# MLP up-projection on an interleaved hi/lo activation tile: wider moving operand, one PSUM bank per feature chunk, and a new squared-ReLU evacuation

A Trainium2 kernel in Tile, reviewed for correctness before it was run.

## The reference

~~~python
import math
import jax, jax.numpy as jnp
from jax import lax
import numpy as np
D_MODEL = 1024
BATCH = 1
SEQ = 256
DEPTH = 1
HEAD_DIM = 64
N_HEADS = D_MODEL // HEAD_DIM
N_HEADS_A = N_HEADS // 2
N_HEADS_B = N_HEADS - N_HEADS_A
WIDTH_A = N_HEADS_A * HEAD_DIM
WIDTH_B = N_HEADS_B * HEAD_DIM
DILATED_PAIRS = ((128, 1), (512, 4), (2048, 16))
MOBA_BLOCK = 256
MOBA_TOPK = 3
MOBA_QUERY_CHUNK = 16
D_FF = 4 * D_MODEL
PLE_DIM = 256
EPS = 1e-6
kernel_name = 'hybrid_dilated_moba_block'
def alibi_slopes(n):
    return jnp.asarray(np.array([2.0 ** (-8.0 * (i + 1) / n) for i in range(n)], dtype=np.float32))
def rmsnorm(x, g):
    xf = x.astype(jnp.float32)
    y = xf * lax.rsqrt(jnp.mean(xf * xf, axis=-1, keepdims=True) + EPS)
    return (y * g.astype(jnp.float32)).astype(x.dtype)
def dilated_branch(q, k, v, slopes, window, dilation):
    b, h, s, hd = q.shape
    nk = window // dilation
    c = nk
    span = dilation * c
    s_pad = -(-s // span) * span
    L = s_pad // dilation
    nc = L // c
    def to_sub(t):
        t = jnp.pad(t, ((0, 0), (0, 0), (0, s_pad - s), (0, 0))).reshape(b, h, L, dilation, hd)
        return jnp.swapaxes(t, 2, 3).reshape(b, h, dilation, nc, c, hd)
    def with_prev(t):
        prev = jnp.pad(t[:, :, :, :-1], ((0, 0), (0, 0), (0, 0), (1, 0), (0, 0), (0, 0)))
        return jnp.concatenate([prev, t], axis=4)
    qs, ks, vs = to_sub(q), to_sub(k), to_sub(v)
    kk, vv = with_prev(ks), with_prev(vs)
    scores = jnp.einsum('bhrnqd,bhrnkd->bhrnqk', qs, kk,
                        preferred_element_type=jnp.float32) * (hd ** -0.5)
    qi = jnp.arange(c)[:, None]
    ki = jnp.arange(2 * c)[None, :]
    m = c + qi - ki
    key_sub = jnp.arange(nc)[:, None, None] * c + ki[None] - c
    valid = (m >= 0) & (m <= nk) & (key_sub >= 0)
    bias = -slopes[None, :, None, None, None, None] * (m * dilation).astype(jnp.float32)
    scores = jnp.where(valid, scores + bias, -jnp.inf)
    lse = jax.nn.logsumexp(scores, axis=-1)
    probs = jnp.exp(scores - lse[..., None])
    out = jnp.einsum('bhrnqk,bhrnkd->bhrnqd', probs, vv, preferred_element_type=jnp.float32)
    def from_sub(t):
        rest = t.shape[5:]
        t = jnp.swapaxes(t.reshape((b, h, dilation, L) + rest), 2, 3)
        return t.reshape((b, h, s_pad) + rest)[:, :, :s]
    return from_sub(out), from_sub(lse)
def dilated_mixture(q, k, v, slopes):
    outs, lses = [], []
    for window, dilation in DILATED_PAIRS:
        o, l = dilated_branch(q, k, v, slopes, window, dilation)
        outs.append(o)
        lses.append(l)
    w = jax.nn.softmax(jnp.stack(lses, 0), axis=0)
    return jnp.sum(w[..., None] * jnp.stack(outs, 0), axis=0)
def moba_attention(q, k, v, slopes):
    b, h, s, hd = q.shape
    bs = MOBA_BLOCK
    s_pad = -(-s // bs) * bs
    nblk = s_pad // bs
    pad = ((0, 0), (0, 0), (0, s_pad - s), (0, 0))
    q, k, v = jnp.pad(q, pad), jnp.pad(k, pad), jnp.pad(v, pad)
    kb = k.reshape(b, h, nblk, bs, hd)
    vb = v.reshape(b, h, nblk, bs, hd)
    kmean = jnp.mean(kb.astype(jnp.float32), axis=3)
    pos = jnp.arange(s_pad)
    own = pos // bs
    gate = jnp.einsum('bhsd,bhnd->bhsn', q.astype(jnp.float32), kmean)
    past = jnp.arange(nblk)[None, :] < own[:, None]
    gate = jnp.where(past, gate, -jnp.inf)
    ksel = min(MOBA_TOPK, nblk)
    _, top_idx = lax.top_k(gate, ksel)
    top_valid = top_idx < own[:, None]
    own_b = jnp.broadcast_to(own[None, None, :, None], (b, h, s_pad, 1)).astype(top_idx.dtype)
    sel = jnp.concatenate([top_idx, own_b], axis=-1)
    sel_valid = jnp.concatenate([top_valid, jnp.ones((b, h, s_pad, 1), dtype=bool)], axis=-1)
    nsel = ksel + 1
    qc = MOBA_QUERY_CHUNK
    nq = s_pad // qc
    scale = hd ** -0.5
    bi = jnp.arange(b)[:, None, None, None]
    hi = jnp.arange(h)[None, :, None, None]
    def chunkify(t):
        t = t.reshape((b, h, nq, qc) + t.shape[3:])
        return jnp.moveaxis(t, 2, 0)
    def step(args):
        q_c, sel_c, val_c, pos_c = args
        kg = kb[bi, hi, sel_c]
        vg = vb[bi, hi, sel_c]
        sc = jnp.einsum('bhqd,bhqjkd->bhqjk', q_c, kg,
                        preferred_element_type=jnp.float32) * scale
        key_pos = sel_c[..., None] * bs + jnp.arange(bs)
        dist = pos_c[None, None, :, None, None] - key_pos
        mask = val_c[..., None] & (dist >= 0)
        sc = jnp.where(mask, sc - slopes[None, :, None, None, None] * dist.astype(jnp.float32), -jnp.inf)
        pr = jax.nn.softmax(sc.reshape(b, h, qc, nsel * bs), axis=-1).reshape(b, h, qc, nsel, bs)
        return jnp.einsum('bhqjk,bhqjkd->bhqd', pr, vg, preferred_element_type=jnp.float32)
    out = lax.map(step, (chunkify(q), chunkify(sel), chunkify(sel_valid), pos.reshape(nq, qc)))
    out = jnp.moveaxis(out, 0, 2).reshape(b, h, s_pad, hd)
    return out[:, :, :s]
def split_heads(t, nh):
    b, s, _ = t.shape
    t = t.reshape(b, s, 3, nh, HEAD_DIM).transpose(2, 0, 3, 1, 4)
    return t[0], t[1], t[2]
def merge_heads(t):
    b, h, s, hd = t.shape
    return t.transpose(0, 2, 1, 3).reshape(b, s, h * hd)
def setup_inputs(seed: int = 0) -> dict:
    key = jax.random.key(seed)
    ks = jax.random.split(key, 16)
    f32 = jnp.float32
    def nrm(k, shape, fan_in):
        return jax.random.normal(k, shape, f32) * fan_in ** -0.5
    def gain(k, shape):
        return 1.0 + 0.02 * jax.random.normal(k, shape, f32)
    return {
        'x': jax.random.normal(ks[0], (BATCH, SEQ, D_MODEL), f32),
        'p': jax.random.normal(ks[1], (DEPTH, BATCH, SEQ, PLE_DIM), f32),
        'g_attn': gain(ks[2], (DEPTH, D_MODEL)),
        'w_in': nrm(ks[3], (DEPTH, D_MODEL, 3 * D_MODEL), D_MODEL),
        'g_out_a': gain(ks[4], (DEPTH, WIDTH_A)),
        'g_out_b': gain(ks[5], (DEPTH, WIDTH_B)),
        'w_out': nrm(ks[6], (DEPTH, D_MODEL, D_MODEL), D_MODEL),
        'g_mlp': gain(ks[7], (DEPTH, D_MODEL)),
        'w_up': nrm(ks[8], (DEPTH, D_MODEL, D_FF), D_MODEL),
        'w_down': nrm(ks[9], (DEPTH, D_FF, D_MODEL), D_FF),
        'g_ple': gain(ks[10], (DEPTH, D_MODEL)),
        'w_ple_gate': nrm(ks[11], (DEPTH, D_MODEL, D_MODEL), D_MODEL),
        'b_ple_gate': 0.02 * jax.random.normal(ks[12], (DEPTH, D_MODEL), f32),
        'w_ple_proj': nrm(ks[13], (DEPTH, PLE_DIM, D_MODEL), PLE_DIM),
        'g_final': gain(ks[14], (D_MODEL,)),
    }
def reference(x, p, g_attn, w_in, g_out_a, g_out_b, w_out, g_mlp, w_up, w_down,
              g_ple, w_ple_gate, b_ple_gate, w_ple_proj, g_final):
    slopes = alibi_slopes(N_HEADS)
    slopes_a = slopes[0::2]
    slopes_b = slopes[1::2]
    h = x
    for i in range(DEPTH):
        hn = rmsnorm(h, g_attn[i])
        qkv = hn @ w_in[i]
        qa, ka, va = split_heads(qkv[..., :3 * WIDTH_A], N_HEADS_A)
        qb, kb, vb = split_heads(qkv[..., 3 * WIDTH_A:], N_HEADS_B)
        ya = rmsnorm(merge_heads(dilated_mixture(qa, ka, va, slopes_a)), g_out_a[i])
        yb = rmsnorm(merge_heads(moba_attention(qb, kb, vb, slopes_b)), g_out_b[i])
        y = jnp.concatenate([ya, yb], axis=-1).astype(h.dtype) @ w_out[i]
        h = h + y
        hn = rmsnorm(h, g_mlp[i])
        h = h + jnp.square(jax.nn.relu(hn @ w_up[i])) @ w_down[i]
        gate = jax.nn.sigmoid(rmsnorm(h, g_ple[i]) @ w_ple_gate[i] + b_ple_gate[i])
        h = h + gate * (p[i] @ w_ple_proj[i])
    return rmsnorm(h, g_final)
_first_inputs = setup_inputs
def setup_inputs(seed=0):
    import zlib
    import numpy as np
    out = dict(_first_inputs(seed))
    spreads = {}
    factors = {'g_attn': 2.684,
     'g_out_a': 5.787,
     'g_out_b': 5.429,
     'g_mlp': 3.915,
     'g_ple': 8.0,
     'b_ple_gate': 8.0,
     'g_final': 2.894}
    for name, (base, spread) in spreads.items():
        noise = np.random.default_rng([zlib.crc32(name.encode()), seed]).standard_normal(out[name].shape)
        drawn = base * np.exp(spread * noise) if base else spread * noise
        out[name] = __import__('jax').numpy.asarray(drawn.astype(out[name].dtype))
    for name, factor in factors.items():
        out[name] = (out[name] * factor).astype(out[name].dtype)
    return out
_narrow_inputs = setup_inputs
def setup_inputs(seed=0):
    out = dict(_narrow_inputs(seed))
    wider = {'g_out_a': 3.97, 'g_out_b': 4.04, 'g_ple': 12.0, 'b_ple_gate': 12.0, 'g_final': 3.25}
    for name, times in wider.items():
        mean = out[name].mean()
        out[name] = (mean + times * (out[name] - mean)).astype(out[name].dtype)
    return out
_drawn_inputs = setup_inputs
def setup_inputs(seed=0):
    import zlib
    import numpy as np
    out = dict(_drawn_inputs(seed))
    spreads = {}
    factors = {}
    for name, (base, spread) in spreads.items():
        noise = np.random.default_rng([zlib.crc32(name.encode()), seed]).standard_normal(out[name].shape)
        drawn = base * np.exp(spread * noise) if base else spread * noise
        out[name] = __import__('jax').numpy.asarray(drawn.astype(out[name].dtype))
    for name, factor in factors.items():
        out[name] = (out[name] * factor).astype(out[name].dtype)
    return out
~~~

## The kernel before

This version passed the check below.

~~~python
import math
from contextlib import ExitStack
import numpy as np
import concourse.bass as bass
import concourse.tile as tile
from concourse import mybir
from concourse._compat import with_exitstack
F32 = mybir.dt.float32
F32R = mybir.dt.float32r
BF16 = mybir.dt.bfloat16
AF = mybir.ActivationFunctionType
ALU = mybir.AluOpType
PSUM = bass.MemoryType.PSUM
P = 128
S = 256
DM = 1024
KT = DM // P
HD = 64
NH = 16
NPAIR = 4
DFF = 4096
EPS = 1e-6
BIG = 1e30
SLOPES = [float(np.float32(2.0 ** (-8.0 * (i + 1) / NH))) for i in range(NH)]
WARM = 30
@with_exitstack
def block_kernel(ctx: ExitStack, tc: tile.TileContext, a: dict):
    nc = tc.nc
    outer = ctx.enter_context(tc.tile_pool(name="outer", bufs=1))
    wraw = ctx.enter_context(tc.tile_pool(name="wraw", bufs=4))
    wspl = ctx.enter_context(tc.tile_pool(name="wspl", bufs=4))
    psum = ctx.enter_context(tc.tile_pool(name="psum", bufs=8, space=PSUM))
    n_ps = [0]
    def bank():
        n_ps[0] += 1
        return psum.tile([P, 512], F32, tag="ps", name=f"ps{n_ps[0]}")
    head = outer.tile([P, 4 * KT + S], F32, name="head")
    gv = head[:, : 4 * KT].rearrange("p (g k) -> p g k", k=KT)
    class Slab:
        def __init__(self, src, nk, g=None, k0=0):
            self.src, self.nk, self.cols, self.g, self.k0 = src, nk, 2048 // nk, g, k0
        def load(self):
            self.raw = wraw.tile([P, self.nk, self.cols], F32, tag="raw", name="raw")
            nc.sync.dma_start(self.raw, self.src)
        def pieces(self):
            out = []
            n = self.nk if self.g is not None else 2
            raw = hi = lo = None
            for i in range(n):
                def piece(i=i, cols=slice(None)):
                    if i == 0 and not cols.start:
                        self.hi = wspl.tile([P, self.nk, self.cols], F32R, tag="hi", name="hi")
                        self.lo = wspl.tile([P, self.nk, self.cols], F32R, tag="lo", name="lo")
                    if self.g is not None:
                        r, h, l = (t[:, i, cols] for t in (self.raw, self.hi, self.lo))
                        sc = gv[:, self.g, self.k0 + i : self.k0 + i + 1]
                        nc.scalar.activation(h, r, AF.Copy, scale=sc)
                        nc.vector.scalar_tensor_tensor(
                            l, r, sc, h.bitcast(F32), op0=ALU.mult, op1=ALU.subtract)
                    else:
                        w = 2048 // n
                        sl = slice(i * w, (i + 1) * w)
                        r, h, l = (t.rearrange("p k c -> p (k c)")[:, sl]
                                   for t in (self.raw, self.hi, self.lo))
                        nc.scalar.activation(h, r, AF.Copy)
                        nc.vector.tensor_tensor(l, r, h.bitcast(F32), op=ALU.subtract)
                out.append(piece)
            return out
    class Unit:
        def __init__(self, slabs, steps, inserts=None, n=None, idle=0):
            self.slabs, self.steps, self.inserts, self.n, self.idle = slabs, steps, inserts or {}, n, idle
    later = []
    first = []
    def defer(n, f):
        later.append([n, f])
    def tick():
        for e in list(later):
            e[0] -= 1
            if e[0] <= 0:
                later.remove(e)
                e[1]()
    def run_units(units):
        first_loads()
        v, qk = ([p for s in slabs_in[u] for p in s.pieces()] for u in range(2))
        for k in range(KT):
            if k in (0, 1, 2, 4):
                x_split(k, k + (1 if k < 2 else 2))
            for col in halves if k == 0 else [slice(None)]:
                v[k](cols=col)
            qk[k]()
            if k == 4:
                x_split(6, 8)
            if k:
                x_squares({1: range(2), 2: range(2, 4), 4: range(4, 6), 5: range(6, 8)}.get(k, ()))
        for i, u in enumerate(units):
            for s in units[i + 2].slabs if i + 2 < len(units) else []:
                s.load()
            todo = [p for s in (units[i + 1].slabs if i + 1 < len(units) else []) for p in s.pieces()]
            made = 0
            ins = dict(u.inserts)
            for f in ins.pop(0, []):
                f()
            for j, step in enumerate(u.steps()):
                want = min(len(todo), math.ceil(len(todo) * max(j + 1 - u.idle, 0) / (0.8 * (u.n - u.idle))))
                while made < want:
                    with ExitStack() as es:
                        for i in first:
                            es.enter_context(tc.issue_after(i.ins))
                        todo[made]()
                    made += 1
                with tc.issue_after(last_mm[0].ins):
                    for f in ins.pop(j + 1, []):
                        f()
                    tick()
            for j in sorted(ins):
                for f in ins[j]:
                    f()
            while made < len(todo):
                todo[made]()
                made += 1
    def mm3(ps, lhs, rhs, start, stop):
        nc.tensor.matmul(ps, lhs[0], rhs[0], start=start, stop=False)
        nc.tensor.matmul(ps, lhs[0], rhs[1], start=False, stop=False)
        last_mm[0] = nc.tensor.matmul(ps, lhs[1], rhs[0], start=False, stop=stop)
    last_mm = [None]
    warm = outer.tile([P, P], BF16, name="warm")
    nc.vector.memset(warm, 0.0)
    wps = bank()
    for _ in range(WARM):
        nc.tensor.matmul(wps[:, :P], warm, warm, start=True, stop=True)
    def act_pair(name):
        hi = outer.tile([P, KT, S], F32R, tag="aThi", name=name + "hi")
        lo = outer.tile([P, KT, S], F32R, tag="aTlo", name=name + "lo")
        return hi, lo
    h_sb = outer.tile([P, 2, DM], F32, name="h_sb")
    stat = outer.tile([P, 64], F32, name="stat")
    mhalf = outer.tile([P, 2], F32, name="mhalf")
    nc.vector.memset(mhalf, -0.5)
    n_stat = [0]
    def st(n=1):
        c = n_stat[0]
        n_stat[0] += n
        return stat[:, c : c + n]
    def rstd_of(sums, n, width):
        ms, r = st(n), st(n)
        nc.vector.tensor_scalar(ms, sums, 1.0 / width, EPS, op0=ALU.mult, op1=ALU.add)
        nc.gpsimd.tensor_tensor(r, ms, mhalf[:, :n], op=ALU.pow)
        return r
    attn_pool = tc.tile_pool(name="attn", bufs=1)
    ap = attn_pool.__enter__()
    win = a["w_in"]
    slabs_in = [[Slab(win[u, :, 4 * i : 4 * i + 4], 4, g=0, k0=4 * i) for i in range(2)]
                for u in range(6)]
    xT = ap.tile([P, KT, S], F32, tag="xy", name="xT")
    aT = act_pair("x")
    x_rows = lambda k0, k1: xT[:, k0:k1] if k0 else head[:, 4 * KT :].unsqueeze(1)
    for s in slabs_in[0] + slabs_in[1]:
        s.raw = wraw.tile([P, 4, 512], F32, tag="raw", name="raw")
        s.load = lambda: None
    nc.scalar.copy(stat[:, 63:], mhalf[:, :1])
    nc.sync.dma_start(head, a["head"])
    halves = [slice(0, 256), slice(256, 512)]
    def block_load(u, k0, k1, col=slice(0, 512)):
        s, r = slabs_in[u][k0 // 4], slice(k0 % 4, (k1 - 1) % 4 + 1)
        nc.sync.dma_start(s.raw[:, r, col], s.src[:, r, col])
    def x_load(k0, k1):
        nc.sync.dma_start(xT[:, k0:k1], a["xT"][:, k0:k1])
    for col in halves:
        block_load(0, 0, 1, col)
    block_load(1, 0, 1)
    x_load(1, 2)
    for u in range(2):
        block_load(u, 1, 2)
    x_load(2, 4)
    for k in (2, 3):
        for u in range(2):
            block_load(u, k, k + 1)
    x_load(4, 8)
    for k in (4, 6):
        for u in range(2):
            block_load(u, k, k + 2)
    def x_split(k0, k1):
        x, hi, lo = x_rows(k0, k1), aT[0][:, k0:k1], aT[1][:, k0:k1]
        nc.scalar.activation(hi, x, AF.Copy)
        nc.vector.tensor_tensor(lo, x, hi.bitcast(F32), op=ALU.subtract)
    consts = ap.tile([P, 3 * S], F32, name="consts")
    ident = outer.tile([P, P], F32, name="ident")
    dist_a, logc, dist_b = (consts[:, i * S : (i + 1) * S] for i in range(3))
    def first_loads():
        nc.sync.dma_start(ident, a["consts"][:, 3 * S :])
        slabs_in[2][0].load()
        nc.sync.dma_start(consts[:, : 2 * S], a["consts"][:, : 2 * S])
        slabs_in[2][1].load()
    def late_loads():
        nc.sync.dma_start(consts[:, 2 * S :], a["consts"][:, 2 * S : 3 * S])
        nc.sync.dma_start(h_sb, a["x"])
    ones = outer.tile([P, P], F32, name="ones")
    nc.vector.memset(ones, 1.0)
    rb = ap.tile([P, S], F32, name="rb")
    xr = {}
    xsq = ap.tile([P, S], F32, name="xsq")
    def x_squares(ks):
        for k in ks:
            x = x_rows(k, k + 1)[:, 0]
            if k == 0:
                nc.scalar.activation(xsq, x, AF.Square)
            else:
                sq = ap.tile([P, S], F32, tag="sq", name="sq", bufs=2)
                nc.scalar.activation(sq, x, AF.Square)
                nc.vector.tensor_tensor(xsq, xsq, sq, op=ALU.add)
    def sum_tokens(sums):
        ps = bank()
        for t in range(2):
            nc.tensor.matmul(ps[:, t : t + 1], sums[:, t * P : (t + 1) * P], ones[:, :1], start=True, stop=True)
        return ps[:, :2]
    def x_stats():
        xr["r"] = rstd_of(sum_tokens(xsq), 2, DM)
        diag = ap.tile([P, 2, P], F32, name="diag")
        for t in range(2):
            iv = nc.vector.tensor_scalar(diag[:, t], ident, xr["r"][:, t : t + 1], None, op0=ALU.mult)
        xr["diag"] = diag
        first[:] = [iv]
    def x_bcast():
        ps = bank()
        for t in range(2):
            nc.tensor.matmul(ps[:, t * P : (t + 1) * P], ones, xr["diag"][:, t], start=True, stop=True)
        first[:] = [nc.vector.tensor_copy(rb, ps[:, :S])]
    pr = {}
    vt = {}
    yT = [[ap.tile([P, NPAIR, S], F32R, name=f"y0{n}") for n in ("hi", "lo")]]
    ysum = [ap.tile([P, S], F32, name=f"ysum{g}") for g in range(2)]
    def evac_qk(g, j, ps_q, ps_k):
        d = pr[g, j] = {}
        q = ap.tile([P, S], F32, tag="q", name="q", bufs=2)
        k = ap.tile([P, S], F32, tag="k", name="k", bufs=2)
        nc.vector.tensor_tensor(q, ps_q[:, :S], rb, op=ALU.mult)
        nc.vector.scalar_tensor_tensor(k, ps_k[:, :S], -(HD ** -0.5), rb, op0=ALU.mult, op1=ALU.mult)
        d["q"] = qh, ql = [ap.tile([P, S], F32R, tag=f"q{n}", name="q", bufs=2) for n in ("hi", "lo")]
        d["k"] = kh, kl = [ap.tile([P, S], F32R, tag=f"k{n}", name="k", bufs=3) for n in ("hi", "lo")]
        nc.scalar.activation(qh, q, AF.Copy)
        nc.vector.tensor_tensor(ql, q, qh.bitcast(F32), op=ALU.subtract)
        ia = nc.scalar.activation(kh, k, AF.Copy)
        iv = nc.vector.tensor_tensor(kl, k, kh.bitcast(F32), op=ALU.subtract)
        first[:] = [ia, iv]
    biases = {}
    def make_bias(g, j):
        bias = biases[g, j] = ap.tile([P, 2, S], F32, tag="bias", name="bias", bufs=2)
        for h in range(2):
            head = 2 * j + h
            sl = SLOPES[2 * head + g]
            nc.gpsimd.tensor_scalar(bias[:, h], dist_b if g else dist_a, sl, 1.0, op0=ALU.mult, op1=ALU.mult)
            if g == 0:
                nc.gpsimd.tensor_tensor(bias[:, h], bias[:, h], logc, op=ALU.subtract)
    def scores(g, j):
        d = pr[g, j]
        ps = [bank(), bank()]
        for c, w, q0 in ((0, S, P), (S, P, 0)):
            for i, (a_, b_) in enumerate(((0, 0), (0, 1), (1, 0))):
                for h in range(2):
                    r = slice(h * HD, (h + 1) * HD)
                    last_mm[0] = nc.tensor.matmul(ps[h][:, c : c + w], d["q"][a_][r, q0 : q0 + P], d["k"][b_][r, :w],
                                                  start=i == 0, stop=i == 2)
        sc = ap.tile([P, 2, 3 * P], F32, tag="sc", name="sc", bufs=2)
        pb = d["p"] = ap.tile([P, 2, 3 * P], F32, tag="pb", name="pb", bufs=2)
        nm = ap.tile([P, 3, 4], F32, tag="nm", name="nm", bufs=3)
        for h in range(2):
            nc.vector.tensor_tensor_reduce(
                sc[:, h, P:], ps[h][:, :S], biases[g, j][:, h], 1.0, 3e38,
                op0=ALU.add, op1=ALU.min, accum_out=nm[:, 0, 2 * h : 2 * h + 1])
            nc.vector.tensor_tensor_reduce(
                sc[:, h, :P], ps[h][:, S : S + P], biases[g, j][:, h, P:], 1.0, 3e38,
                op0=ALU.add, op1=ALU.min, accum_out=nm[:, 0, 2 * h + 1 : 2 * h + 2])
        for h in range(2):
            for i, sl in ((0, slice(P, 3 * P)), (1, slice(0, P))):
                c = slice(2 * h + i, 2 * h + i + 1)
                nc.scalar.activation(pb[:, h, sl], sc[:, h, sl], AF.Exp, bias=nm[:, 0, c], scale=-1.0,
                                     accum_out=nm[:, 1, c])
        nc.vector.reciprocal(nm[:, 2], nm[:, 1])
        for h in range(2):
            for i, sl in ((0, slice(P, 3 * P)), (1, slice(0, P))):
                c = slice(2 * h + i, 2 * h + i + 1)
                nc.gpsimd.tensor_scalar(pb[:, h, sl], pb[:, h, sl], nm[:, 2, c], 1.0,
                                        op0=ALU.mult, op1=ALU.mult)
    def turn(g, j):
        d = pr[g, j]
        d["pT"] = []
        for h in range(2):
            ps = bank()
            for c in range(3):
                nc.tensor.transpose(ps[:, c * P : (c + 1) * P], d["p"][:, h, c * P : (c + 1) * P], ident)
            pT = ap.tile([P, 3 * P], F32, tag="pT", name="pT", bufs=8)
            (nc.scalar.copy if h else nc.vector.tensor_copy)(pT, ps[:, : 3 * P])
            d["pT"].append(pT)
    def values(g, j):
        d = pr[g, j]
        ps = bank()
        v = vt[g]
        for h in range(2):
            cols = slice((2 * j + h) * HD, (2 * j + h + 1) * HD)
            o = ps[h * HD : (h + 1) * HD]
            nc.tensor.matmul(o[:, :S], v[:, 0, cols], d["pT"][h][:, :S], start=True, stop=False)
            nc.tensor.matmul(o[:, P:S], v[:, 1, cols], d["pT"][h][:, S:], start=False, stop=True)
        yh, yl = yT[g]
        nc.scalar.activation(yh[:, j], ps[:, :S], AF.Copy)
        nc.vector.tensor_tensor(yl[:, j], ps[:, :S], yh[:, j].bitcast(F32), op=ALU.subtract)
        if j == 0:
            nc.scalar.activation(ysum[g], ps[:, :S], AF.Square)
        else:
            sq = ap.tile([P, S], F32, tag="sq", name="sq", bufs=2)
            nc.scalar.activation(sq, ps[:, :S], AF.Square)
            nc.gpsimd.tensor_tensor(ysum[g], ysum[g], sq, op=ALU.add)
    yr = {}
    def y_stats(g):
        if g == 0:
            y1 = ap.tile([P, 2, NPAIR, S], F32R, tag="xy", name="y1")
            yT.append([y1[:, 0], y1[:, 1]])
        yr[g] = rstd_of(sum_tokens(ysum[g]), 2, NPAIR * P)
    def qk_steps(u, g, j0):
        def steps():
            sl = slabs_in[u]
            tiles = {}
            def one(c, k):
                if k == 0:
                    tiles[c] = bank()
                s = sl[k // 4]
                col = slice(c * P, (c + 1) * P)
                mm3(tiles[c][:, :S], (s.hi[:, k % 4, col], s.lo[:, k % 4, col]), (aT[0][:, k], aT[1][:, k]),
                    k == 0, k == KT - 1)
            for j in range(2):
                for k in range(KT):
                    for c in (2 * j, 2 * j + 1):
                        one(c, k)
                        if k == KT - 1 and c % 2:
                            qk_ps[g, j0 + j] = tiles[c - 1], tiles[c]
                        yield
        return steps
    qk_ps = {}
    held = {}
    def v_evac(g):
        for t in range(2):
            ia = nc.scalar.activation(vt[g][:, t], held[g][t], AF.Copy, scale=xr["r"][:, t : t + 1])
        first.append(ia)
    def v_step(u, g, k, t):
        if k == t == 0:
            vt[g] = ap.tile([P, 2, 512], F32, tag="vt", name="vt", bufs=2)
            held[g] = [bank() for _ in range(2)]
        s = slabs_in[u][k // 4]
        tok = slice(t * P, (t + 1) * P)
        mm3(held[g][t], (aT[0][:, k, tok], aT[1][:, k, tok]), (s.hi[:, k % 4], s.lo[:, k % 4]),
            k == 0, k == KT - 1)
    def v_steps(u, g):
        def steps():
            for k in range(KT):
                for t in range(2):
                    v_step(u, g, k, t)
                    yield
        return steps
    def first_steps():
        tiles = []
        for k in range(KT):
            if k == 0:
                vt[0] = ap.tile([P, 2, 512], F32, tag="vt", name="vt", bufs=2)
                held[0] = [bank() for _ in range(2)]
                s = slabs_in[0][0]
                for col in halves:
                    for t in range(2):
                        tok = slice(t * P, (t + 1) * P)
                        mm3(held[0][t][:, col], (aT[0][:, 0, tok], aT[1][:, 0, tok]),
                            (s.hi[:, 0, col], s.lo[:, 0, col]), not col.start, False)
                yield
                yield
            else:
                for t in range(2):
                    v_step(0, 0, k, t)
                    yield
            s = slabs_in[1][k // 4]
            for c in range(4):
                if k == 0:
                    tiles.append(bank())
                col = slice(c * P, (c + 1) * P)
                mm3(tiles[c][:, :S], (s.hi[:, k % 4, col], s.lo[:, k % 4, col]), (aT[0][:, k], aT[1][:, k]),
                    k == 0, k == KT - 1)
                if k == KT - 1 and c % 2:
                    qk_ps[0, c // 2] = tiles[c - 1], tiles[c]
                yield
    E_ = lambda g, j: (lambda: evac_qk(g, j, *qk_ps[g, j]))
    B_ = lambda g, j: (lambda: make_bias(g, j))
    S_ = lambda g, j: (lambda: scores(g, j))
    T_ = lambda g, j: (lambda: turn(g, j))
    V_ = lambda g, j: (lambda: values(g, j))
    Y_ = lambda g: (lambda: y_stats(g))
    VE = lambda g: (lambda: v_evac(g))
    units = [
        Unit(slabs_in[0] + slabs_in[1], first_steps,
             {33: [x_stats], 42: [x_bcast], 46: [VE(0), B_(0, 0)], 48: [E_(0, 0)]}, 60, 33),
        Unit(slabs_in[2], qk_steps(2, 0, 2),
             {3: [E_(0, 1)], 8: [S_(0, 0), B_(0, 1), late_loads], 16: [E_(0, 2)], 22: [S_(0, 1), B_(0, 2)],
              24: [T_(0, 0)], 30: [V_(0, 0)]}, 32),
        Unit(slabs_in[3], qk_steps(3, 1, 0),
             {0: [E_(0, 3)], 5: [S_(0, 2), B_(0, 3)], 7: [T_(0, 1)], 13: [V_(0, 1)], 16: [E_(1, 0)],
              18: [S_(0, 3), B_(1, 0)], 20: [T_(0, 2)], 26: [V_(0, 2)], 30: [S_(1, 0), B_(1, 1)]}, 32),
        Unit(slabs_in[4], qk_steps(4, 1, 2),
             {0: [E_(1, 1), T_(0, 3)], 6: [V_(0, 3)], 11: [S_(1, 1), B_(1, 2)], 13: [T_(1, 0)], 16: [E_(1, 2)],
              20: [Y_(0)], 25: [S_(1, 2), B_(1, 3)], 27: [T_(1, 1)]}, 32),
        Unit(slabs_in[5], v_steps(5, 1),
             {0: [E_(1, 3)], 6: [S_(1, 3)], 8: [T_(1, 2)], 14: [T_(1, 3)]}, 16),
    ]
    slabs_out = [Slab(a["w_out"][i], 2, g=1, k0=2 * i) for i in range(4)]
    hsum = st(4)
    def o_steps(g):
        def steps():
            for i, (t, n) in enumerate(((0, 0), (1, 0), (0, 1), (1, 1))):
                ps = bank()
                for k in range(NPAIR):
                    s = slabs_out[2 * g + k // 2]
                    tok, col = slice(t * P, (t + 1) * P), slice(n * 512, (n + 1) * 512)
                    mm3(ps, (yT[g][0][:, k, tok], yT[g][1][:, k, tok]),
                        (s.hi[:, k % 2, col], s.lo[:, k % 2, col]), k == 0, k == NPAIR - 1)
                    yield
                nc.vector.scalar_tensor_tensor(
                    h_sb[:, t, col], ps, yr[g][:, t : t + 1], h_sb[:, t, col],
                    op0=ALU.mult, op1=ALU.add)
                if g:
                    defer(4 if i < 3 else 7, lambda t=t, n=n: (to_features(aT2, t, n), row_sum(hsum, t, n)))
        return steps
    def to_features(dst, t, n):
        ps = bank()
        for c in range(4):
            nc.tensor.transpose(ps[:, c * P : (c + 1) * P],
                                h_sb[:, t, (4 * n + c) * P : (4 * n + c + 1) * P], ident)
        v = ps.rearrange("p (c t) -> p c t", t=P)
        o = [d[:, 4 * n : 4 * n + 4, t * P : (t + 1) * P] for d in dst]
        nc.scalar.activation(o[0], v, AF.Copy)
        nc.vector.tensor_tensor(o[1], v, o[0].bitcast(F32), op=ALU.subtract)
    def row_sum(dst, t, n):
        junk = outer.tile([P, 512], F32, tag="junk2", name="junk2", bufs=1)
        nc.scalar.activation(junk, h_sb[:, t, n * 512 : (n + 1) * 512], AF.Square,
                             accum_out=dst[:, 2 * t + n : 2 * t + n + 1])
    def rstd_h(sums):
        s2 = st(2)
        v = sums.rearrange("p (t n) -> p t n", n=2)
        nc.vector.tensor_tensor(s2, v[:, :, 0], v[:, :, 1], op=ALU.add)
        return rstd_of(s2, 2, DM)
    state = {}
    def alloc_aT2():
        state["aT2"] = act_pair("h")
    class Lazy:
        def __init__(self, name): self.name = name
        def __getitem__(self, i): return state[self.name][i]
        def __iter__(self): return iter(state[self.name])
    aT2 = Lazy("aT2")
    units += [
        Unit(slabs_out[:2], o_steps(0),
             {0: [VE(1)], 2: [V_(1, 0)], 3: [V_(1, 1)], 4: [V_(1, 2)], 5: [V_(1, 3)], 11: [Y_(1)]}, 16),
        Unit(slabs_out[2:], o_steps(1), {0: [alloc_aT2]}, 16),
    ]
    NU = DFF // 512
    slabs_up = [[Slab(a["w_up"][u, :, 4 * i : 4 * i + 4], 4, g=2, k0=4 * i) for i in range(2)] for u in range(NU)]
    slabs_dn = [[Slab(a["w_down"][2 * u + i], 2) for i in range(2)] for u in range(NU)]
    slab_ple = Slab(a["w_ple"], 2)
    slabs_gt = [[Slab(a["w_gate"][n, :, 4 * i : 4 * i + 4], 4, g=3, k0=4 * i) for i in range(2)] for n in range(2)]
    mp = {}
    uT = {}
    def open_mlp():
        attn_pool.__exit__(None, None, None)
        mp["p"] = ctx.enter_context(tc.tile_pool(name="mlp", bufs=1))
        m = mp["p"]
        mp["ple"] = m.tile([P, 2, DM], F32, name="ple")
        mp["bg"] = m.tile([P, 2, DM], F32, name="bg")
        nc.sync.dma_start(mp["bg"], bass.AP(tensor=a["bg"].tensor, offset=a["bg"].offset, ap=[[0, P], [DM, 2], [1, DM]]))
        pT = m.tile([P, 2, S], F32, name="pTin")
        nc.sync.dma_start(pT, a["pT"])
        mp["p2"] = [m.tile([P, 2, S], F32R, name=f"p2{i}") for i in range(2)]
        nc.scalar.activation(mp["p2"][0], pT, AF.Copy)
        nc.vector.tensor_tensor(mp["p2"][1], pT, mp["p2"][0].bitcast(F32), op=ALU.subtract)
    def act(u, q, ps, c):
        m = mp["p"]
        w = c * S
        r = m.tile([P, w], F32, tag=f"r{c}", name="r", bufs=2)
        nc.scalar.activation(r, ps[:, :w], AF.Relu)
        sq = m.tile([P, w], F32, tag=f"sq{c}", name="sq", bufs=2)
        nc.gpsimd.tensor_tensor(sq, r, r, op=ALU.mult)
        o = [t.rearrange("p c s -> p (c s)")[:, q * S : q * S + w] for t in uT[u]]
        nc.scalar.activation(o[0], sq, AF.Copy)
        nc.vector.tensor_tensor(o[1], sq, o[0].bitcast(F32), op=ALU.subtract)
    def up_steps(u):
        def steps():
            if u == 0:
                open_mlp()
            uT[u] = [mp["p"].tile([P, 4, S], F32R, tag=f"u{n}", name="u", bufs=3) for n in ("hi", "lo")]
            def one(ps, c, k):
                s = slabs_up[u][k // 4]
                col = slice(c * P, (c + 1) * P)
                mm3(ps, (s.hi[:, k % 4, col], s.lo[:, k % 4, col]), (aT2[0][:, k], aT2[1][:, k]), k == 0, k == KT - 1)
            if u == 0:
                b = [bank() for _ in range(4)]
                for kk in range(2):
                    for c in range(4):
                        for k in range(4 * kk, 4 * kk + 4):
                            one(b[c][:, :S], c, k)
                            yield
                        if kk:
                            act(u, c, b[c], 1)
            else:
                for cc in range(2):
                    ps = bank()
                    for c in (2 * cc, 2 * cc + 1):
                        for k in range(KT):
                            one(ps[:, (c % 2) * S : (c % 2 + 1) * S], c, k)
                            yield
                    act(u, 2 * cc, ps, 2)
        return steps
    dn = {}
    gsum = st(4)
    def r2_stats():
        r = rstd_h(hsum)
        r2 = st(2)
        nc.vector.tensor_tensor(r2, r, r, op=ALU.mult)
        dn["r2"] = r2
    def dn_steps(u):
        def steps():
            if u == 0:
                dn["ps"] = {(t, n): bank() for t in range(2) for n in range(2)}
            def one(t, n, c):
                s = slabs_dn[u][c // 2]
                tok, col = slice(t * P, (t + 1) * P), slice(n * 512, (n + 1) * 512)
                mm3(dn["ps"][t, n], (uT[u][0][:, c, tok], uT[u][1][:, c, tok]),
                    (s.hi[:, c % 2, col], s.lo[:, c % 2, col]), u == 0 and c == 0, u == NU - 1 and c == 3)
            if u < NU - 1:
                for c in range(4):
                    for t in range(2):
                        for n in range(2):
                            one(t, n, c)
                            yield
                return
            state["aT2"] = act_pair("g")
            for t in range(2):
                for n in range(2):
                    for c in range(4):
                        one(t, n, c)
                        yield
                    col = slice(n * 512, (n + 1) * 512)
                    nc.vector.scalar_tensor_tensor(h_sb[:, t, col], dn["ps"][t, n], dn["r2"][:, t : t + 1],
                                                   h_sb[:, t, col], op0=ALU.mult, op1=ALU.add)
                    defer(3, lambda t=t, n=n: (to_features(aT2, t, n), row_sum(gsum, t, n)))
        return steps
    def ple_steps():
        for t in range(2):
            for n in range(2):
                ps = bank()
                tok, col = slice(t * P, (t + 1) * P), slice(n * 512, (n + 1) * 512)
                for k in range(2):
                    mm3(ps, (mp["p2"][0][:, k, tok], mp["p2"][1][:, k, tok]),
                        (slab_ple.hi[:, k, col], slab_ple.lo[:, k, col]), k == 0, k == 1)
                    yield
                nc.scalar.copy(mp["ple"][:, t, col], ps)
    fin = {}
    osum = [st(8), st(8)]
    PIECES = [[(0, 512), (512, 512)], [(0, 256), (256, 256), (512, 256), (768, 256)]]
    ORDER = [[(0, 0), (1, 0)], [(0, 1), (1, 1), (1, 2), (1, 3)]]
    def gate_unit(n):
        def steps():
            for t, i in ORDER[n]:
                c, w = PIECES[t][i]
                ps = bank()[:, :w]
                tok, col = slice(t * P, (t + 1) * P), slice(c % 512, c % 512 + w)
                for k in range(KT):
                    s = slabs_gt[c // 512][k // 4]
                    mm3(ps, (aT2[0][:, k, tok], aT2[1][:, k, tok]), (s.hi[:, k % 4, col], s.lo[:, k % 4, col]),
                        k == 0, k == KT - 1)
                    yield
                if n == 0 and t == 0:
                    fin["r"] = rstd_h(gsum)
                gate_out(ps, t, i)
        return Unit(slabs_gt[n], steps, None, KT * len(ORDER[n]))
    def gate_out(ps, t, i):
        m = mp["p"]
        c, w = PIECES[t][i]
        col = slice(c, c + w)
        last = i == len(PIECES[t]) - 1
        bias, gain = mp["bg"][:, 0], mp["bg"][:, 1]
        z = m.tile([P, 512], F32, tag="z", name="z", bufs=2)[:, :w]
        nc.vector.scalar_tensor_tensor(z, ps, fin["r"][:, t : t + 1], bias[:, col], op0=ALU.mult, op1=ALU.add)
        sg = m.tile([P, 512], F32, tag="sg", name="sg", bufs=2)[:, :w]
        nc.scalar.activation(sg, z, AF.Sigmoid)
        so = osum[t]
        mean, r = so[:, 6:7], so[:, 7:8]
        if i == 0:
            fin["hg", t] = m.tile([P, DM], F32, tag="hg", name="hg", bufs=2)
        hg = fin["hg", t]
        h = h_sb[:, t, col]
        nc.vector.tensor_tensor(sg, sg, mp["ple"][:, t, col], op=ALU.mult)
        nc.vector.tensor_tensor(h, h, sg, op=ALU.add)
        if last and t == 1:
            nc.vector.tensor_tensor_reduce(z, h, h, 1.0, 0.0, op0=ALU.mult, op1=ALU.add,
                                           accum_out=so[:, i : i + 1])
        else:
            nc.scalar.activation(z, h, AF.Square, accum_out=so[:, i : i + 1])
        nc.gpsimd.tensor_tensor(hg[:, col], h, gain[:, col], op=ALU.mult)
        if not last:
            nc.gpsimd.tensor_scalar(mean, so[:, i : i + 1], 1.0 / DM, mean if i else EPS, op0=ALU.mult, op1=ALU.add)
            return
        nc.vector.scalar_tensor_tensor(mean, so[:, i : i + 1], 1.0 / DM, mean, op0=ALU.mult, op1=ALU.add)
        nc.gpsimd.tensor_tensor(r, mean, mhalf[:, :1], op=ALU.pow)
        out = a["out"]
        nc.vector.tensor_scalar(hg[:, :512], hg[:, :512], r, None, op0=ALU.mult)
        nc.sync.dma_start(out[t, :, :512], hg[:, :512])
        nc.scalar.activation(hg[:, 768:], hg[:, 768:], AF.Copy, scale=r)
        nc.gpsimd.tensor_scalar(hg[:, 512:768], hg[:, 512:768], r, 1.0, op0=ALU.mult, op1=ALU.mult)
        nc.sync.dma_start(out[t, :, 512:], hg[:, 512:])
    units.append(Unit(slabs_up[0], up_steps(0), {8: [r2_stats]}, 32))
    units.append(Unit([slab_ple], ple_steps, None, 8))
    for u in range(1, NU):
        units.append(Unit(slabs_up[u], up_steps(u), None, 32))
        units.append(Unit(slabs_dn[u - 1], dn_steps(u - 1), None, 16))
    units.append(Unit(slabs_dn[NU - 1], dn_steps(NU - 1), None, 16))
    for n in range(2):
        units.append(gate_unit(n))
    run_units(units)
def _tables():
    d = 128 + np.arange(P)[:, None] - np.arange(S)[None, :]
    ok = d >= 0
    cnt = (ok & (d <= 128)).astype(int) + (ok & (d % 4 == 0)) + (ok & (d % 16 == 0))
    dist_a = np.where(cnt > 0, d, BIG)
    dist_b = np.where(ok, d, BIG)
    logc = np.log(np.maximum(cnt, 1))
    return np.concatenate([dist_a, logc, dist_b, np.eye(P)], axis=1).astype(np.float32)
def kernel(**inputs):
    import concourse.bacc as _bacc
    import concourse.tile as _tile
    from concourse.bass_utils import run_bass_kernel_spmd as _run
    i = {k: np.asarray(v) for k, v in inputs.items()}
    c = np.ascontiguousarray
    def rows(w, nk):
        return c(w.reshape(-1, nk, P, w.shape[1]).transpose(0, 2, 1, 3))
    x = i["x"][0]
    w_in = i["w_in"][0]
    order = []
    for g in range(2):
        base = 3 * 512 * g
        qk = lambda j: [np.arange(base + o + j * P, base + o + (j + 1) * P) for o in (0, 512)]
        v = [np.arange(base + 1024, base + 1536)]
        order += qk(0) + qk(1) + qk(2) + qk(3) + v if g else v + qk(0) + qk(1) + qk(2) + qk(3)
    w_in = w_in[:, np.concatenate(order)]
    def cols(w, n):
        return c(w.reshape(KT, P, -1, n).transpose(2, 1, 0, 3))
    vec = lambda v: v.reshape(KT, P).T
    xT = c(x.T.reshape(KT, P, S).transpose(1, 0, 2))
    g = np.stack([vec(i["g_attn"][0]), vec(np.concatenate([i["g_out_a"][0], i["g_out_b"][0]])),
                  vec(i["g_mlp"][0]), vec(i["g_ple"][0])], axis=1)
    arrays = {
        "xT": xT,
        "x": c(x.reshape(2, P, DM).transpose(1, 0, 2)),
        "pT": c(i["p"][0, 0].T.reshape(2, P, S).transpose(1, 0, 2)),
        "head": c(np.concatenate([g.reshape(P, -1), xT[:, 0]], axis=1)),
        "bg": c(np.stack([i["b_ple_gate"][0], i["g_final"]])),
        "consts": _tables(),
        "w_in": cols(w_in, 512),
        "w_out": rows(i["w_out"][0], 2),
        "w_up": cols(i["w_up"][0], 512),
        "w_down": rows(i["w_down"][0], 2),
        "w_ple": rows(i["w_ple_proj"][0], 2)[0],
        "w_gate": cols(i["w_ple_gate"][0], 512),
    }
    nc = _bacc.Bacc("TRN2", target_bir_lowering=False, num_devices=1)
    aps = {k: nc.dram_tensor(f"in_{k}", v.shape, F32, kind="ExternalInput").ap() for k, v in arrays.items()}
    aps["out"] = nc.dram_tensor("out_0", (2, P, DM), F32, kind="ExternalOutput").ap()
    with _tile.TileContext(nc) as tc:
        block_kernel(tc, aps)
    r = _run(nc, [{f"in_{k}": v for k, v in arrays.items()}], core_ids=[0])
    return r.results[0]["out_0"].reshape(1, S, DM)
~~~

## The change

The split activations now live in one tile, `both`, with the hi and lo halves side by side for each feature block. One 512-column matmul can then multiply the hi weights by both halves at once. The up-projection therefore issues two matmuls per step where `mm3` issued three. The left half of the bank holds hi·hi and the right half collects the two cross terms. `act` adds the halves, applies squared ReLU on GpSimd as `max(z, 0) * z`, and splits the result again for the down-projection.

~~~diff
--- before.py
+++ after.py
@@ -128,11 +128,10 @@
     wps = bank()
     for _ in range(WARM):
         nc.tensor.matmul(wps[:, :P], warm, warm, start=True, stop=True)
     def act_pair(name):
-        hi = outer.tile([P, KT, S], F32R, tag="aThi", name=name + "hi")
-        lo = outer.tile([P, KT, S], F32R, tag="aTlo", name=name + "lo")
-        return hi, lo
+        both = outer.tile([P, KT, 2, S], F32R, tag="aT", name=name)
+        return both[:, :, 0], both[:, :, 1], both.rearrange("p k h s -> p k (h s)")
     h_sb = outer.tile([P, 2, DM], F32, name="h_sb")
     stat = outer.tile([P, 64], F32, name="stat")
     mhalf = outer.tile([P, 2], F32, name="mhalf")
     nc.vector.memset(mhalf, -0.5)
@@ -472,44 +471,40 @@
         nc.sync.dma_start(pT, a["pT"])
         mp["p2"] = [m.tile([P, 2, S], F32R, name=f"p2{i}") for i in range(2)]
         nc.scalar.activation(mp["p2"][0], pT, AF.Copy)
         nc.vector.tensor_tensor(mp["p2"][1], pT, mp["p2"][0].bitcast(F32), op=ALU.subtract)
-    def act(u, q, ps, c):
+    def act(u, q, ps):
         m = mp["p"]
-        w = c * S
-        r = m.tile([P, w], F32, tag=f"r{c}", name="r", bufs=2)
-        nc.scalar.activation(r, ps[:, :w], AF.Relu)
-        sq = m.tile([P, w], F32, tag=f"sq{c}", name="sq", bufs=2)
-        nc.gpsimd.tensor_tensor(sq, r, r, op=ALU.mult)
-        o = [t.rearrange("p c s -> p (c s)")[:, q * S : q * S + w] for t in uT[u]]
-        nc.scalar.activation(o[0], sq, AF.Copy)
-        nc.vector.tensor_tensor(o[1], sq, o[0].bitcast(F32), op=ALU.subtract)
+        b = m.tile([P, S], F32, tag="r", name="r", bufs=3)
+        nc.scalar.copy(b, ps[:, S:])
+        z = m.tile([P, S], F32, tag="z0", name="z0", bufs=3)
+        nc.vector.tensor_tensor(z, ps[:, :S], b, op=ALU.add)
+        sq = m.tile([P, S], F32, tag="sq", name="sq", bufs=3)
+        nc.gpsimd.scalar_tensor_tensor(sq, z, 0.0, z, op0=ALU.max, op1=ALU.mult)
+        hi, lo = (t[:, q] for t in uT[u])
+        nc.scalar.activation(hi, sq, AF.Copy)
+        nc.vector.tensor_tensor(lo, sq, hi.bitcast(F32), op=ALU.subtract)
     def up_steps(u):
         def steps():
             if u == 0:
                 open_mlp()
             uT[u] = [mp["p"].tile([P, 4, S], F32R, tag=f"u{n}", name="u", bufs=3) for n in ("hi", "lo")]
             def one(ps, c, k):
                 s = slabs_up[u][k // 4]
                 col = slice(c * P, (c + 1) * P)
-                mm3(ps, (s.hi[:, k % 4, col], s.lo[:, k % 4, col]), (aT2[0][:, k], aT2[1][:, k]), k == 0, k == KT - 1)
-            if u == 0:
-                b = [bank() for _ in range(4)]
-                for kk in range(2):
-                    for c in range(4):
-                        for k in range(4 * kk, 4 * kk + 4):
-                            one(b[c][:, :S], c, k)
-                            yield
-                        if kk:
-                            act(u, c, b[c], 1)
-            else:
-                for cc in range(2):
-                    ps = bank()
-                    for c in (2 * cc, 2 * cc + 1):
-                        for k in range(KT):
-                            one(ps[:, (c % 2) * S : (c % 2 + 1) * S], c, k)
-                            yield
-                    act(u, 2 * cc, ps, 2)
+                nc.tensor.matmul(ps, s.hi[:, k % 4, col], aT2[2][:, k], start=k == 0, stop=False)
+                last_mm[0] = nc.tensor.matmul(ps[:, S:], s.lo[:, k % 4, col], aT2[0][:, k],
+                                              start=False, stop=k == KT - 1)
+            b = [None] * 4
+            for ks in (range(4), range(4, 8)) if u == 0 else (range(8),):
+                for c in range(4):
+                    if ks[0] == 0:
+                        b[c] = bank()
+                    for k in ks:
+                        one(b[c], c, k)
+                        yield
+                    if ks[-1] == KT - 1:
+                        act(u, c, b[c])
         return steps
     dn = {}
     gsum = st(4)
     def r2_stats():
~~~

## The check

The check is the build for the chip, then a run in the instruction-level simulator with its race detector on. The run must end, and the outputs must be finite and agree with the reference within bounds. The ways it can end:

A. it passes
B. a data race: two accesses to the same memory (SBUF, PSUM or DRAM) that nothing orders, a PSUM bank conflict among them
C. a semaphore race: a wait that different increments can meet, or an increment or clear that is not ordered with a wait and can change what the wait sees
D. deadlock or hang: instructions wait on each other for ever, whether the build finds the cycle, the simulator stops, or the run times out
E. NaN or inf turns up in an output or on the way
F. wrong values: finite, but they differ from the reference by more than the check allows
G. a read of memory that was never written or still holds another tile's data, or an access out of bounds
H. the build refuses the kernel: no space, an operand or instruction that the hardware rules do not allow, or a check of the builder such as low-precision accumulation
I. the chip stops the program with an error

## The review, before the run

**Slot of the shared activation tile.** Tags `aThi` and `aTlo` become one tag, `aT`, in a pool with one buffer. The size is 8·2·256·4 = 16 KiB per partition, the same as the two old tiles together.
- Three tiles use the slot in turn: x, h and g.
- The last reader of x is `v_steps(5, 1)`, and h is first written by a deferred `to_features` in `o_steps(1)`.
- The last reader of h is `up_steps(7)`, and g is first written inside the last `dn_steps`.
- Each first write comes after all readers of the previous tile in program order, so no slot cycle forms.

**Views.** `both[:, :, 0]` and `both[:, :, 1]` are [P, 8, 256] with a row step of 512 elements. Every old use (`[:, k0:k1]`, `[:, k]`, `[:, k, tok]`, `.bitcast(F32)`) keeps its shape and a unit inner step. The pair is now a triple, and `to_features` iterates over it. The third slice is built but never used, so it is harmless. If the dependency tracker takes bounding ranges for the strided halves, it only adds order.

**Coverage of the wide read.** `aT2[2][:, k]` reads hi and lo for all 256 tokens.
- In the first up unit, steps 1–16 use k < 4, whose four writes (t = 0, 1, hi and lo) come from n = 0.
- The n = 1, t = 1 transpose is deferred 7 ticks and lands after step 7. Features k ≥ 4 are first read at step 17.
- No byte is read before it is written.

**Matmul group.** The first matmul covers 512 fp32 columns, exactly one bank, and starts at k = 0.
- It clears the written-bits of the bank and sets them on all columns. The second matmul then adds into `ps[:, S:]`.
- Left is Wh·xh; right is Wh·xl + Wl·xh. These are the same three terms as `mm3`.
- `stop` is only ever set on the right half. The passing `values` does likewise: columns 0–127 there get `stop=False` only, and the whole range is then read. By the Trainium skill's PSUM page, last_mm has no observable effect.
- A 512-column F32R moving operand is already used in `v_step`.

**PSUM banks.** The down-projection holds four of eight banks from its first unit to its last. Each later up unit uses four banks in sequence, and each is released after its own `act`. That is 4 + 4 = 8. The first up unit holds four before `dn["ps"]` exists.

**Bank access in `act`.**
- `nc.scalar.copy(b, ps[:, S:])` depends on the last cross-term matmul.
- The vector add needs `b`, so it follows the ScalarE read of the same bank.
- The add has one PSUM input and one SBUF input, which is legal.
- PE is meanwhile in another bank.

**SBUF work tiles.** `r`, `z0` and `sq` take 3·3·1 KiB = 9 KiB, against 12 KiB before. Their lifetimes follow a straight chain: ScalarE, VectorE, GpSimd, then ScalarE and VectorE. `uT` keeps three buffers and its old order against `dn_steps`.

**Step count.** The first unit yields 2·4·4 = 32 and the others 4·8 = 32, matching `n=32`. Inserts and weight-split pacing are unchanged. `last_mm[0]` is still set every step.

**Numerics.** `(z max 0) * z` equals relu(z)². Negative z gives -0, which splits cleanly. The two halves add in fp32.

**Least trusted place.** `nc.gpsimd.scalar_tensor_tensor(sq, z, 0.0, z, op0=ALU.max, op1=ALU.mult)` is the only instruction form with no precedent on its engine here. The old kernel used only `tensor_tensor` and `tensor_scalar` on GpSimd. `make_bias` even spends two GpSimd instructions where this fused form would need one.
- Operands are fp32 SBUF tiles of equal shape, and PSUM is not touched, so the GpSimd rule on PSUM holds.
- Nothing in the code or the skill pages forbids the form. The residual risk is a build refusal because the engine lacks the instruction.

Chances: A 0.62, B 0.02, C 0.01, D 0.03, E 0.01, F 0.03, G 0.02, H 0.25, I 0.01.

Forecast: A.

## The result

The version was refused by the build.

~~~text
ValueError: I-1676: Engine Pool is invalid for TensorScalarPtr instruction. Must be DVE. A scalar_tensor_tensor runs only on the Vector engine (DVE), and the compiler refuses the program. Use nc.vector.scalar_tensor_tensor
  line 614, in block_kernel: run_units(units)
  line 103, in run_units: for j, step in enumerate(u.steps()):
  line 506, in steps: act(u, c, b[c])
  line 482, in act: nc.gpsimd.scalar_tensor_tensor(sq, z, 0.0, z, op0=ALU.max, op1=ALU.mult)
~~~

## The repair

A later version passed the same check. Against the failing version:

~~~diff
--- before.py
+++ after.py
@@ -479,7 +479,7 @@
         z = m.tile([P, S], F32, tag="z0", name="z0", bufs=3)
         nc.vector.tensor_tensor(z, ps[:, :S], b, op=ALU.add)
         sq = m.tile([P, S], F32, tag="sq", name="sq", bufs=3)
-        nc.gpsimd.scalar_tensor_tensor(sq, z, 0.0, z, op0=ALU.max, op1=ALU.mult)
+        nc.vector.scalar_tensor_tensor(sq, z, 0.0, z, op0=ALU.max, op1=ALU.mult)
         hi, lo = (t[:, q] for t in uT[u])
         nc.scalar.activation(hi, sq, AF.Copy)
         nc.vector.tensor_tensor(lo, sq, hi.bitcast(F32), op=ALU.subtract)
~~~

## Why

**The fault.** One line in the new `act` causes it:

`nc.gpsimd.scalar_tensor_tensor(sq, z, 0.0, z, op0=ALU.max, op1=ALU.mult)`

It computes `max(z, 0) * z` in one fused instruction and assigns it to GpSimd, which the message calls Pool. The message says "Engine Pool is invalid for TensorScalarPtr instruction. Must be DVE", and adds that "A scalar_tensor_tensor runs only on the Vector engine (DVE)". The objection is to the pair of instruction form and engine. Shapes, dtypes, memory and operand values play no part in it.

**How the build reaches it.** `run_units(units)` walks the units in order, and the attention and output units never call `act`. The first unit that does is `Unit(slabs_up[0], up_steps(0), ...)`.

With `u == 0` the first pass, `range(4)`, yields 4·4 = 16 steps. Its `ks[-1]` is 3, so `act` is skipped. The second pass reaches `ks[-1] == KT - 1`, and its first chunk adds four more yields. The first call is therefore `act(u, c, b[c])` with `c == 0`, made when the loop asks for the step after the twentieth.

In that call the ScalarE copy and the vector add are written first. The GpSimd line comes next, and it is the last frame in the trace. The trace prints neither `u` nor `c`, but the engine is fixed in the line, so the first call must be refused. The simulator never starts.

**The instruction name alone would mislead.** The earlier kernel, which passed, has `nc.gpsimd.tensor_scalar(pb[:, h, sl], pb[:, h, sl], nm[:, 2, c], 1.0, ...)`, with a per-partition scalar on GpSimd. So a pointer scalar on GpSimd is not what is refused, and the refused line uses the immediate 0.0 anyway. The message's third sentence, on `scalar_tensor_tensor`, is the rule to carry away.

**The repair.** It changes one word: `nc.gpsimd` becomes `nc.vector`. The operands, the two ops and the result stay the same, and the instruction now goes to the engine that the message requires. This cures the fault. The repaired version, with the rest of the change kept, passed the check, so the check found no race or wrong value behind the refusal. `z` and `sq` are SBUF tiles, so the move brings in no PSUM access.

**What has nothing to do with it.** The repaired version keeps the rest of the change and passes the same check:
- the interleaved `both` tile under the single tag `aT`;
- the 512-column matmul into a whole bank;
- the second matmul into `ps[:, S:]`, with `stop` set only there;
- the one-bank-per-chunk order in `up_steps`;
- the three work tiles with `bufs=3`.

**What is not settled.** No timing is shown. The repair gives VectorE three instructions per chunk in `act` (the add, the fused square, the `lo` subtraction) and leaves GpSimd none.

An alternative that keeps work on GpSimd is the earlier form: a ScalarE `AF.Relu` followed by `nc.gpsimd.tensor_tensor(sq, r, r, op=ALU.mult)`. Both instruction forms passed in the earlier kernel. Their use in the new `act` is not run.

## On a chip

The program does not get as far as a chip: the message says that "the compiler refuses the program". What the Pool engine would do with such an instruction is not shown. This rests on the tool message alone.

## The review in hindsight

The review picked out the very line, called it "the only instruction form with no precedent on its engine here", and named a build refusal as the residual risk. It gave H 0.25 and still forecast A.

The step that went wrong is what was drawn from "Nothing in the code or the skill pages forbids the form." The sentence holds for the pages, but the missing prohibition was taken as leave to use the form. Operand shapes, dtypes and the PSUM rule were checked, but none of these shows that the engine has the instruction.

The code held stronger evidence than the review drew from it. The passing kernel calls `scalar_tensor_tensor` at six places: `Slab.pieces`, `evac_qk`, `o_steps`, `dn_steps`, and twice in `gate_out`. All six are on `nc.vector`. On `nc.gpsimd` it uses only `tensor_tensor` and `tensor_scalar`.

The review saw that `make_bias` spends two GpSimd instructions where one fused form would do for `g == 0`. That pattern does not prove the rule, but together with the six places it makes refusal likelier than one chance in four.

The rest of the review, on the slot, the banks, the matmul group and the step count, agrees with the repaired version, which passed with those parts unchanged.

## What to carry to other kernels

When a change moves an operation to another engine or fuses two into one, check that the engine accepts that instruction form; legal operands do not settle it. `scalar_tensor_tensor` belongs on `nc.vector`: the build refuses it on `nc.gpsimd`, although `tensor_tensor` and `tensor_scalar` passed there. If a form appears on only one engine throughout a kernel that passes, treat its first use on another engine as unproven.
